# A change to a kernel

A Trainium2 kernel in raw Bass. Each change is traced through the code before it is run; then its result is given, and at the end why.

## The inputs

From the reference program:

~~~python
D_MODEL = 1024
BATCH = 1
SEQ = 512
DEPTH = 1
D_MIX = D_MODEL
D_POOL = D_MIX // 2
POOL_WINDOWS = (2, 4, 8, 16)
N_POOL_GROUPS = len(POOL_WINDOWS)
POOL_GROUP = D_POOL // N_POOL_GROUPS
D_SSM = D_MIX - D_POOL
SSM_GROUP = 16
N_SSM_GROUPS = D_SSM // SSM_GROUP
SSM_STATE = 64
N_DIR = 2
DT_MIN = 0.001
DT_MAX = 0.1
N_EXPERT_GROUPS = 4
EXPERTS_PER_GROUP = 8
TOP_K_IN_GROUP = 2
D_EXPERT = D_MODEL // 4
D_PLE = 256
RMS_EPS = 1e-6
kernel_name = 'hymba_pool_s5_hmoe_block'
F32 = jnp.float32
~~~

The reference program's inputs, by name, type and shape:

~~~text
x: float32 [1, 512, 1024]
p: float32 [1, 1, 512, 256]
g_mix: float32 [1, 1024]
w_in: float32 [1, 1024, 1024]
pool_w: float32 [1, 4, 128, 128]
pool_scale: float32 [1, 512]
ssm_a_re: float32 [1, 2, 32, 64]
ssm_a_im: float32 [1, 2, 32, 64]
ssm_log_dt: float32 [1, 2, 32]
ssm_b_re: float32 [1, 2, 32, 64, 16]
ssm_b_im: float32 [1, 2, 32, 64, 16]
ssm_c_re: float32 [1, 2, 32, 16, 64]
ssm_c_im: float32 [1, 2, 32, 16, 64]
ssm_d: float32 [1, 512]
glu_w: float32 [1, 512, 512]
glu_b: float32 [1, 512]
w_out: float32 [1, 1024, 1024]
g_ffn: float32 [1, 1024]
router_grp_w: float32 [1, 1024, 4]
router_grp_b: float32 [1, 4]
router_exp_w: float32 [1, 4, 1024, 8]
router_exp_b: float32 [1, 4, 8]
exp_w_gate: float32 [1, 4, 8, 1024, 256]
exp_w_up: float32 [1, 4, 8, 1024, 256]
exp_w_down: float32 [1, 4, 8, 256, 1024]
g_ple: float32 [1, 1024]
ple_gate_w: float32 [1, 1024, 1024]
ple_gate_b: float32 [1, 1024]
ple_proj_w: float32 [1, 256, 1024]
g_final: float32 [1024]
~~~

## The kernel

This version passes the check below. Parts that the changes do not touch are left out, as marked.

~~~python
from contextlib import ExitStack
import concourse.bass as bass
import numpy as np
from concourse import mybir
ALU = mybir.AluOpType
ACT = mybir.ActivationFunctionType
AX = mybir.AxisListType
F32 = mybir.dt.float32
I32 = mybir.dt.int32
P = 128
T = 512
DM = 1024
NT = T // P
KC = DM // P
DP = 512
WINDOWS = (2, 4, 8, 16)
PAD = 8
PW_ = T + 2 * PAD
G = 32
CH = 16
NS = 64
# ... lines 22 to 45 left out
def constants():
# ... lines 47 to 50 left out
    for i, w in enumerate(WINDOWS):
# ... lines 52 to 64 left out
C_ID, C_TRI, C_ONE, C_EDGE, C_NUM, C_LOW, C_PAIR, C_HALF, C_PLACE, C_END = (
    0, 128, 256, 384, 448, 480, 488, 496, 497, 625)
def at(t, parts, off, dims):
    p0, p1 = parts
    width = t.shape[1]
    return bass.AP(t, p0 * width + off, [[width, p1 - p0]] + [list(d) for d in dims])
def dr(a, off, dims):
    return bass.AP(a.tensor, off, [list(d) for d in dims])
# ... lines 73 to 78 left out
        self.eng, self.sem, self.n = eng, sem, 0
# ... lines 80 to 85 left out
def build(nc, A, out):
    ctx = ExitStack()
    with ctx:
        def sb(name, width, dt=F32):
            return ctx.enter_context(nc.sbuf_tensor(name, [P, width], dt))
        def sem(name):
            return ctx.enter_context(nc.semaphore(name))
        def scratch(name, shape, dt=F32):
            return nc.dram_tensor(name, shape, dt, kind="Internal").ap()
        ALL = (0, P)
        FWD, BWD = (0, NS), (NS, P)
        ring = sb("ring", 12 * PIECE)
        h = sb("h", NT * DM)
        big = sb("big", KC * DM)
        ut = sb("ut", KC * T)
        moe = sb("moe", 6144)
        zbuf = sb("zbuf", NB * T + 4 * PW_)
        cst = sb("cst", C_END)
        rw = sb("rw", KC * (NG + NE))
        vec = sb("vec", 24 + 28)
# ... lines 106 to 117 left out
        vrow = sb("vrow", P)
        bank = [ctx.enter_context(nc.psum_tensor(f"bank{k}", [P, 512], F32)) for k in range(8)]
        V_MIX, V_FFN, V_PLE, V_POOL, V_D, V_GLU, V_FB = 0, 8, 36, 24, 28, 32, 44
        S_SS, S_RS, S_EPS, S_W1, S_W2, S_SS2, S_RS2, S_SS3, S_RS3, S_SS4, S_RS4, S_HALF, S_WARM = (
# ... lines 122 to 130 left out
        R_X = R_T + 4096
# ... lines 132 to 141 left out
        R_LAM = R_X
# ... lines 143 to 145 left out
        M_WT, M_XO, M_XN = 0, 0, 0
        M_PT, M_PW = 4096, 4096 + 2 * PW_
# ... lines 148 to 151 left out
        for name, n in (("pr", NT * 32), ("pa", 2 * NT * 32), ("px", NT * 32), ("gm", NT), ("d4", NT * 4), ("e4", NT * 4), ("gs", NT), ("gp", NT),
                        ("g1", NT * 4), ("g2", NT), ("goh", NT * 4), ("sel", NT * 8),
                        ("m1", NT), ("q1", NT * 8), ("q2", NT), ("oh1", NT * 8), ("s2", NT * 8), ("m2", NT),
                        ("q3", NT * 8), ("q4", NT), ("oh2", NT * 8), ("df", NT), ("ex", NT), ("dn", NT),
                        ("M1", NT * 32), ("M2", NT * 32), ("MS", NT * 32), ("rk", 2 * NT), ("rk31", NT),
                        ("rh", 2 * NT * 32), ("pm", 2 * NT),
                        ("wb", 2 * NT), ("pb", 2 * NT * 32), ("r1", NT), ("r2", NT), ("e1", NT), ("e2", NT), ("mx", 1)):
            Q[name] = q
            q += n
        assert q <= 4096
        z_d = scratch("z_d", [P, G * NCH])
        k_d = scratch("k_d", [G * CH, 15 * CH])
        v_d = scratch("v_d", [T, DM])
        h_d = scratch("h_d", [T, DM])
        tbl_d = scratch("tbl_d", [T * NE, 1], I32)
        pairs_d = scratch("pairs_d", [4 * T, DM // 2])
        ld_c, ld_small, ld_vec, ld_win0, ld_win1, ld_b, ld_craw, ld_poolw = (
            sem(n) for n in ("ld_c", "ld_small", "ld_vec", "ld_win0", "ld_win1", "ld_b", "ld_craw", "ld_poolw"))
        ld_x = [sem(f"ld_x{t}") for t in range(NT)]
        ld_wout0, ld_wlow, ld_wout1, ld_glu, ld_ppw, ld_wple, ld_fin = (
            sem(n) for n in ("ld_wout0", "ld_wlow", "ld_wout1", "ld_glu", "ld_ppw", "ld_wple", "ld_fin"))
        gu_ready = [sem(f"gu_ready{k}") for k in range(LOADS)]
        down_ready = [sem(f"down_ready{k}") for k in range(LOADS)]
        h_stored, h_back = sem("h_stored"), sem("h_back")
        half_in, x1_done = sem("half_in"), sem("x1_done")
        cmb_ps = sem("cmb_ps")
# ... lines 178 to 186 stand in the diff
        win_ps, zs_done, zs_stored = sem("win_ps"), sem("zs_done"), sem("zs_stored")
        u_ready = [sem(f"u_ready{m}") for m in range(NB)]
        w_built, wt_ps, wt_done, e_ps, e_done = (
            sem(n) for n in ("w_built", "wt_ps", "wt_done", "e_ps", "e_done"))
        cw_built, k_ps, k_done, k_stored, toep_ready, tu_done = (
            sem(n) for n in ("cw_built", "k_ps", "k_done", "k_stored", "toep_ready", "tu_done"))
        zp_ps, zp_done, diff_done, a_ps, a_done, wo0_ps, wo0_sb, wo0_done = (
            sem(n) for n in ("zp_ps", "zp_done", "diff_done", "a_ps", "a_done", "wo0_ps", "wo0_sb", "wo0_done"))
        scan_a, scan_b, xo_fwd, xo_bwd, y_ps, y_even, y_odd, yt_ps = (
            sem(n) for n in ("scan_a", "scan_b", "xo_fwd", "xo_bwd", "y_ps", "y_even", "y_odd", "yt_ps"))
        yd_done, zg_done, glu_ps, gate_done, cat_done, wo1_ps, h_done = (
            sem(n) for n in ("yd_done", "zg_done", "glu_ps", "gate_done", "cat_done", "wo1_ps", "h_done"))
        v_done, log_ps, logit_sb = sem("v_done"), sem("log_ps"), sem("logit_sb")
        v_stored = sem("v_stored")
        d4_done, ex_done, mask_done, rank_ps, place_done, tbl_ps, slot_done, tbl_filled, tbl_set, idx_done = (
            sem(n) for n in ("d4_done", "ex_done", "mask_done", "rank_ps", "place_done", "tbl_ps", "slot_done",
                             "tbl_filled", "tbl_set", "idx_done"))
        ppt_ps, ppt_sb, pp_ps, pp_done = sem("ppt_ps"), sem("ppt_sb"), sem("pp_ps"), sem("pp_done")
        x_zero = sem("x_zero")
        xg_ready = [sem(f"xg_ready{k}") for k in range(XBUF)]
        ys_stored = [sem(f"ys_stored{k}") for k in range(YBUF)]
        xT_ps, xT_sb, gu_ps, sg_sb, hg_sb, hT_ps, hT_sb, dn_ps, dn_sb = (
            sem(n) for n in ("xT_ps", "xT_sb", "gu_ps", "sg_sb", "hg_sb", "hT_ps", "hT_sb", "dn_ps", "dn_sb"))
        o_w, o_tbl, o_idx, o_xg, o_st, o_turn = (sem("o_" + n) for n in ("w", "tbl", "idx", "xg", "st", "turn"))
        moe_done, eps_set = sem("moe_done"), sem("eps_set")
        ld_pairs = [sem(f"ld_pairs{t}") for t in range(NT)]
# ... lines 213 to 215 left out
        ident = at(cst, ALL, C_ID, [[1, P]])
        ident32 = at(cst, (0, 32), C_ID, [[1, 32]])
# ... lines 218 to 220 left out
        K_BANK = (2, 1, 6, 7, 4, 5)
# ... lines 222 to 239 left out
        def place(p):
            i = SPOT[p]
            return ((ring, i * PIECE) if i < 12 else (big, (i - 12) * PIECE) if i < 16 else
                    (zbuf, (i - 16) * PIECE) if i < 18 else (h, (i - 18) * PIECE) if i < 20 else (ut, (i - 20) * PIECE))
        E_RN, E_SG, E_O = 2 * PIECE, 4 * PIECE, 2 * PIECE
        E_PPW, E_PIN, E_PPT = 10 * PIECE, 11 * PIECE, 11 * PIECE + NT * DPLE
        NA = NT - 1
        E_WPLE = (8 * PIECE, 0)
        O_SLOT = 3 * PIECE
        E_S = E_PIN
        M_GF, M_BP = 4096, 5120
        def stores(e):
            return 16 * (e // YBUF + (e % YBUF == 2))
        x_d = A["x"].rearrange("b s d -> (b s) d")
        wg_d = A["exp_w_gate"].rearrange("l g e d f -> (l g e) d f")
        wu_d = A["exp_w_up"].rearrange("l g e d f -> (l g e) d f")
        wd_d = A["exp_w_down"].rearrange("l g e f d -> (l g e) f d")
        out_d = out.rearrange("b s d -> (b s) d")
        block = ctx.enter_context(nc.Block())
        def vcol(c):
            return at(vec, ALL, c, [[1, 1]])
        def lam(k):
            return at(ring, (0, G), R_LAM + k * P, [[1, P]])
        def most(eng):
            return eng.value_load(at(flag, (0, 1), 0, [[1, 1]]), min_val=0, max_val=T)
        def load_piece(eng, e, k, to, done):
            w = (wg_d, wu_d, wd_d)[k]
            eng.dma_start(at(to[0], ALL, to[1], [[1, PIECE]]),
                          w[e].rearrange("(p j) f -> p (j f)", p=P)).then_inc(done, 16)
        def weights(eng, p):
            e, k = p // 3, p % 3
# ... lines 271 to 281 stand in the diff
                                 dr(A[name], d * G * NS * CH, [[CH, NS], [NS * CH, G], [1, CH]])
                                 ).then_inc(ld_b, 16)
            for n, name in enumerate(("ssm_c_re", "ssm_c_im")):
                for d in range(2):
                    sp.dma_start(at(ring, ALL, R_CRAW + n * 4 * P + d * NS, [[P, NB], [1, NS]]),
                                 dr(A[name], d * G * CH * NS, [[NS, P], [GB * CH * NS, NB], [1, NS]])
                                 ).then_inc(ld_craw, 16)
            for n, name in enumerate(("pool_scale", "ssm_d", "glu_b")):
                sp.dma_start(at(vrow, (4 * n, 4 * n + 4), 0, [[1, P]]),
                             dr(A[name], 0, [[P, 4], [1, P]])).then_inc(ld_vec, 16)
            sp.dma_start(at(vec, ALL, V_FFN, [[1, KC]]), dr(A["g_ffn"], 0, [[KC, P], [1, KC]])).then_inc(ld_vec, 16)
# ... lines 293 to 299 stand in the diff
            sp.dma_start(at(rw, ALL, 0, [[NG + NE, KC], [1, NG]]),
                         dr(A["router_grp_w"], 0, [[NG, P], [P * NG, KC], [1, NG]])).then_inc(ld_poolw, 16)
            for g in range(NG):
                sp.dma_start(at(rw, ALL, NG + g * NEG, [[NG + NE, KC], [1, NEG]]),
                             dr(A["router_exp_w"], g * DM * NEG, [[NEG, P], [P * NEG, KC], [1, NEG]])
                             ).then_inc(ld_poolw, 16)
            sp.dma_start(at(rbias, ALL, 0, [[1, NG]]), dr(A["router_grp_b"], 0, [[0, P], [1, NG]])
                         ).then_inc(ld_poolw, 16)
            sp.dma_start(at(rbias, ALL, NG, [[1, NE]]), dr(A["router_exp_b"], 0, [[0, P], [1, NE]])
                         ).then_inc(ld_poolw, 16)
            for m in range(NB):
                sp.wait_ge(zs_done, m + 1)
                for g in range(GB):
                    sp.dma_start(dr(z_d, (m * GB + g) * NCH, [[G * NCH, CH], [CH * G * NCH, L], [1, NCH]]),
                                 at(zbuf, (CH * g, CH * g + CH), Z_SSM + m * T, [[NCH, L], [1, NCH]])
                                 ).then_inc(zs_stored, 16)
                sp.wait_ge(zs_stored, 16 * GB * (m + 1))
                sp.dma_start(at(ring, ALL, R_U + m * T, [[1, T]]),
                             dr(z_d, m * T, [[G * NCH, P], [1, T]])).then_inc(u_ready[m], 16)
            sp.wait_ge(k_ps, 6)
            for c, done in ((2, ld_wout0), (0, ld_wlow)):
                sp.dma_start(at(big, ALL, c * DM, [[DM, 2], [1, DM]]),
                             dr(A["w_out"], c * P * DM, [[DM, P], [P * DM, 2], [1, DM]])).then_inc(done, 16)
            sp.wait_ge(k_done, 6)
            for hh in range(2):
                for row, slot, lag, n in ((0, 1, 8, 7), (CH, 2, 0, 7), (2 * CH, 0, 7, 1)):
                    p0 = hh * NS + row
                    sp.dma_start(dr(k_d, hh * 16 * CH * 15 * CH + lag * CH,
# ... lines 328 to 332 left out
            for s in range(L):
                sp.dma_start(at(ring, (CH * s, CH * s + CH), R_T, [[P, G], [1, P]]),
                             dr(k_d, (L - 1 - s) * CH, [[15 * CH, CH], [CH * 15 * CH, G], [1, P]])
                             ).then_inc(toep_ready, 16)
            sp.wait_ge(zp_ps, NB)
            sp.dma_start(at(big, ALL, 4 * DM, [[DM, 4], [1, DM]]),
                         dr(A["w_out"], 4 * P * DM, [[DM, P], [P * DM, 4], [1, DM]])).then_inc(ld_wout1, 16)
            sp.wait_ge(tu_done, 1)
            sp.dma_start(at(ring, ALL, R_GLU, [[DP, 4], [1, DP]]),
                         dr(A["glu_w"], 0, [[DP, P], [P * DP, 4], [1, DP]])).then_inc(ld_glu, 16)
# ... lines 343 to 366 left out
            for p in range(NPIECE, 3 * NE):
                e, k = AFTER[p] // 3, AFTER[p] % 3
                if AFTER[p] == 34:
                    sp.wait_ge(dn_ps, 11)
                    sp.wait_ge(gu_ps, 12)
                    sp.dma_start(at(ring, ALL, E_PIN, [[DPLE, NT], [1, DPLE]]),
                                 dr(A["p"], 0, [[DPLE, P], [P * DPLE, NT], [1, DPLE]])).then_inc(ld_ppw, 16)
                    sp.dma_start(at(ring, ALL, E_PPW, [[DM, 2], [1, DM]]),
                                 dr(A["ple_proj_w"], 0, [[DM, P], [P * DM, 2], [1, DM]])).then_inc(ld_ppw, 16)
# ... lines 376 to 389 left out
            def load_gate(half, first, n, done):
                sp.dma_start(at(ring, ALL, E_WPLE[half] + first * 512, [[512, n], [1, 512]]),
                             dr(A["ple_gate_w"], first * P * DM + half * 512, [[DM, P], [P * DM, n], [1, 512]])
                             ).then_inc(done, 16)
            def load_pairs(t):
                sp.dma_start(at(big, ALL, t * 2 * DM, [[1, 2 * DM]]),
                             dr(pairs_d, t * P * 2 * DM, [[2 * DM, P], [1, 2 * DM]])).then_inc(ld_pairs[t], 16)
            sp.wait_ge(gu_ps, NE - 5)
            sp.dma_start(at(h, ALL, 0, [[DM, NT], [1, DM]]),
                         dr(h_d, 0, [[DM, P], [P * DM, NT], [1, DM]])).then_inc(h_back, 16)
# ... lines 400 to 410 left out
            load_pairs(3)
            sp.dma_start(at(moe, ALL, M_BP, [[1, DM]]),
                         dr(A["ple_gate_b"], 0, [[0, P], [1, DM]])).then_inc(ld_fin, 16)
            sp.dma_start(at(moe, ALL, M_GF, [[1, DM]]),
                         dr(A["g_final"], 0, [[0, P], [1, DM]])).then_inc(ld_fin, 16)
            for t in range(NT - 1):
                sp.wait_ge(fin_done, t + 1)
                sp.dma_start(out_d[t * P:(t + 1) * P, :], at(ring, ALL, E_O + t * DM, [[1, DM]])
                             ).then_inc(stored, 16)
            t = NT - 1
            for n in range(2):
                sp.wait_ge(fin_done, NT + n)
                sp.dma_start(out_d[t * P:(t + 1) * P, n * 512:(n + 1) * 512],
                             at(ring, ALL, E_O + t * DM + n * 512, [[1, 512]])).then_inc(stored, 16)
            sp.wait_ge(stored, 16 * (NT + 1))
        @block.scalar
        def _(act):
            def copy(o, i, signal):
                act.activation(o, i, ACT.Copy).then_inc(signal, 1)
            def mean_root(src, junk, ss, t, done):
                act.activation(junk, src, ACT.Square, accum_out=at(small, ALL, ss + t, [[1, 1]])).then_inc(done, 1)
            def warm(k, function=ACT.Sqrt):
                act.activation(at(small, ALL, S_WARM + k, [[1, 1]]), at(small, ALL, S_EPS, [[1, 1]]), function)
            def take(j, gain):
                act.activation(at(ut, ALL, j * T, [[1, T]]), bank[j][:, :], ACT.Copy, scale=vcol(gain + j)
                               ).then_inc(ut_done, 1)
# ... lines 437 to 451 stand in the diff
            def x_root(t):
                act.wait_ge(ss_done, t + 1)
# ... lines 454 to 475 stand in the diff
            def zs_out(m):
                act.wait_ge(win_ps, m + 1)
                copy(at(zbuf, ALL, Z_SSM + m * T, [[1, NCH], [NCH, L]]),
                     at(bank[m % 2], ALL, 0, [[L, NCH], [1, L]]), zs_done)
            zs_out(0)
            act.wait_ge(pow_done, 1)
            for ri in range(2):
                pw = R_PW + ri * 9 * G
# ... lines 484 to 490 stand in the diff
            act.activation(at(vec, ALL, V_POOL, [[1, 28]]), bank[6][:, 0:28], ACT.Copy).then_inc(c_done, 1)
            def wt_out(b, hb):
                act.wait_ge(wt_ps, 2 * b + hb + 1)
                if b >= 2:
                    act.wait_ge(e_ps, b - 1)
                for ri in range(2):
                    copy(at(moe, ALL, M_WT + (b % 2) * 2048 + ri * 1024 + hb * 512, [[1, 512]]),
                         bank[B_WT + ri][:, :], wt_done)
            def e_out(b):
                act.wait_ge(e_ps, b + 1)
                src = bank[E_BANK[b]]
                copy(at(ring, FWD, R_X + 64 + b * GB, [[1, GB], [64, NCH]]),
                     at(src, FWD, 0, [[NCH, GB], [1, NCH]]), e_done)
                copy(at(ring, BWD, R_X + 64 * NCH + b * GB, [[1, GB], [-64, NCH]]),
                     at(src, BWD, 0, [[NCH, GB], [1, NCH]]), e_done)
            def zp_out(i):
                act.wait_ge(zp_ps, i + 1)
                copy(at(zbuf, ALL, Z_POOL + ZP_ORDER[i] * PW_ + PAD, [[1, T]]), bank[i % 2][:, :], zp_done)
            def xo_out(c):
                a, b = XO_CUT[c:c + 2]
                act.wait_ge(scan_b, b - 2)
                copy(at(moe, FWD, M_XO + a, [[NCH, 2 * G], [1, b - a]]),
                     at(ring, FWD, R_X + 64 * a, [[1, 2 * G], [64, b - a]]), xo_fwd)
                if b < NCH:
                    copy(at(moe, BWD, M_XO + NCH - b, [[NCH, 2 * G], [1, b - a]]),
                         at(ring, BWD, R_X + 64 * (b - 1), [[1, 2 * G], [-64, b - a]]), xo_bwd)
# ... lines 517 to 536 left out
            for k in range(6):
                n = 3 * 9 * CH if k < 5 else 9 * CH
                act.wait_ge(k_ps, k + 1)
                copy(at(ring, ALL, R_K + k * 27 * CH, [[1, n]]), bank[K_BANK[k]][:, 0:n], k_done)
            def a_out(i):
                m = ZP_ORDER[i]
                act.wait_ge(a_ps, i + 1)
                act.activation(at(ut, ALL, m * T, [[1, T]]), bank[P_BANK[i]][:, :], ACT.Copy, scale=vcol(V_POOL + m)
# ... lines 545 to 551 left out
            def wo0_out(n):
                act.wait_ge(wo0_ps, n + 1)
                least(act, wo0_done, n - 1)
                copy(at(moe, ALL, M_PT + (n % 2) * 512, [[1, 512]]), bank[A_BANK[n % 3]][:, :], wo0_sb)
# ... lines 556 to 565 left out
            for b in (0, 2):
                act.wait_ge(y_ps, b + 1)
                copy(*y_split(b), y_even)
            for i, m in enumerate(M_ORDER):
# ... lines 570 to 580 left out
            def scaled_rows(t):
                act.wait_ge(rstd_done, NT + t + 1)
                act.activation(at(zbuf, ALL, t * DM, [[1, P], [P, KC]]), at(h, ALL, t * DM, [[KC, P], [1, KC]]),
                               ACT.Copy, scale=at(small, ALL, S_RS2 + t, [[1, 1]])).then_inc(v_done, 1)
            for t in range(NA):
# ... lines 586 to 588 left out
                act.activation(at(small, ALL, S_RS2 + t, [[1, 1]]), at(small, ALL, S_SS2 + t, [[1, 1]]), ACT.Sqrt,
                               bias=at(small, ALL, S_EPS, [[1, 1]]), scale=1.0 / DM).then_inc(rms_root, 1)
# ... lines 591 to 598 left out
            act.activation(at(small, ALL, S_RS2 + t, [[1, 1]]), at(small, ALL, S_SS2 + t, [[1, 1]]), ACT.Sqrt,
                           bias=at(small, ALL, S_HALF, [[1, 1]]), scale=1.0 / DM).then_inc(rms_root, 1)
            scaled_rows(t)
            warm(5, ACT.Exp)
            act.wait_ge(d4_done, 1)
            act.activation(at(moe, ALL, Q["e4"], [[1, NT * 4]]), at(moe, ALL, Q["d4"], [[1, NT * 4]]), ACT.Exp
                           ).then_inc(ex_done, 1)
            act.wait_ge(d4_done, 2)
            act.activation(at(moe, ALL, Q["ex"], [[1, NT]]), at(moe, ALL, Q["df"], [[1, NT]]), ACT.Exp
# ... lines 608 to 614 left out
            def y_out(e):
                act.wait_ge(dn_ps, e + 1)
                least(act, ys_stored[e % YBUF], stores(e))
                copy(at(moe, ALL, M_Y + e % YBUF * 512, [[1, 512]]), bank[4 + e % 2][:, :], dn_sb)
            def p_rows_out():
                act.wait_ge(ppt_ps, 2)
                for j in range(2):
                    copy(at(ring, ALL, E_PPT + j * T, [[1, T]]), bank[PP_BANK[j]][:, :], ppt_sb)
                copy(at(ring, ALL, E_S, [[1, T]]), bank[7][:, :], ppt_sb)
            def pp_out(n):
                act.wait_ge(pp_ps, n + 1)
                copy(at(zbuf, ALL, n * 512, [[1, 512]]), bank[PP_BANK[n % 2]][:, :], pp_done)
# ... lines 627 to 640 left out
            with act.If(most(act) > CAP):
                act.wait_ge(dn_sb, NE)
                with act.Fori(1, ROUNDS) as r:
                    with act.Fori(0, NE) as e:
# ... lines 645 to 650 left out
                        copy(at(moe, ALL, M_Y, [[1, 512]]), bank[4][:, :], dn_sb)
# ... lines 652 to 654 left out
            def root(ss, rs, junk, t, count):
                mean_root(at(h, ALL, t * DM, [[1, DM]]), at(ring, ALL, junk + t * DM, [[1, DM]]), ss, t, ss_done)
                act.wait_ge(ss_done, NT + count)
                act.activation(at(small, ALL, rs + t, [[1, 1]]), at(small, ALL, ss + t, [[1, 1]]), ACT.Sqrt,
                               bias=at(small, ALL, S_EPS, [[1, 1]]), scale=1.0 / DM).then_inc(rms_root, 1)
# ... lines 660 to 677 left out
                sigmoid(2 * t + 1)
                warm(2 + t)
                if t == 0:
                    norm3(NT - 1)
                norm4(t)
            sigmoid(2 * NT - 2)
            square_half(2 * NT - 2, S_HALF)
            sigmoid(2 * NT - 1)
            warm(2 + NT)
            square_half(2 * NT - 1, S_SS4 + NT - 1)
            act.wait_ge(ss_done, 4 * NT + 1)
            act.wait_ge(half_root, 2)
            act.activation(at(small, ALL, S_RS4 + NT - 1, [[1, 1]]), at(small, ALL, S_SS4 + NT - 1, [[1, 1]]), ACT.Sqrt,
                           bias=at(small, ALL, S_HALF, [[1, 1]]), scale=1.0 / DM).then_inc(rms_root, 1)
        @block.vector
        def _(dve):
            own = Chain(dve, dve_step)
            def tt(o, a, b, op):
                return dve.tensor_tensor(o, a, b, op)
            def seq(ins):
                own.do(ins)
                own.settle()
            def inverse(col, n, count):
                dve.wait_ge(rms_root, count)
                o = at(small, ALL, col, [[1, n]])
# ... lines 703 to 718 stand in the diff
            seq(dve.scalar_tensor_tensor(lam(5), lam(6), -TP1, lam(5), ALU.mult, ALU.add))
# ... lines 720 to 726 stand in the diff
            for first in (0, KC // 2):
                normalise(moe, M_XN, NT - 1, S_RS, first, KC // 2).then_inc(xn_done, 1)
            seq(tt(lam(10), are, are, ALU.mult))
            seq(tt(lam(11), aim, aim, ALU.mult))
            seq(tt(lam(10), lam(10), lam(11), ALU.add))
            seq(dve.reciprocal(lam(10), lam(10)))
# ... lines 733 to 739 stand in the diff
            seq(tt(lam(6), lam(5), are, ALU.mult))
            seq(tt(lam(7), lam(13), aim, ALU.mult))
            seq(tt(lam(6), lam(6), lam(7), ALU.add))
            seq(tt(lam(14), lam(6), lam(10), ALU.mult))
            seq(tt(lam(6), lam(13), are, ALU.mult))
            seq(tt(lam(7), lam(5), aim, ALU.mult))
            seq(tt(lam(6), lam(6), lam(7), ALU.subtract))
            tt(lam(15), lam(6), lam(10), ALU.mult).then_inc(lam_done, 1)
            def grid(off, dims):
                return at(ring, ALL, off, dims)
            dve.wait_ge(lam_ps, 1)
            pr, pi = R_PW, R_PW + 9 * G
            own.do(dve.tensor_copy(grid(R_PW + G, [[9 * G, 2], [1, G]]), at(bank[7], ALL, 0, [[G, 2], [1, G]])))
            own.do(dve.memset(grid(pr, [[1, G]]), 1.0))
            own.do(dve.memset(grid(pi, [[1, G]]), 0.0))
            for lo, n in ((1, 1), (1, 2), (1, 4)):
                by = lo + n - 1
                rng, cst_ = [[G, n], [1, G]], [[0, n], [1, G]]
                src_r, src_i = grid(pr + lo * G, rng), grid(pi + lo * G, rng)
                by_r, by_i = grid(pr + by * G, cst_), grid(pi + by * G, cst_)
                dst_r, dst_i = grid(pr + (by + 1) * G, rng), grid(pi + (by + 1) * G, rng)
                tmp_r, tmp_i = grid(R_TMP, rng), grid(R_TMP + n * G, rng)
                own.settle()
                own.do(tt(dst_r, src_r, by_r, ALU.mult))
                own.do(tt(tmp_r, src_i, by_i, ALU.mult))
                own.do(tt(dst_i, src_r, by_i, ALU.mult))
# ... lines 766 to 829 left out
            own.do(dve.memset(at(big, FWD, B_KB + CH, kb), 0.0))
            own.do(dve.memset(at(big, BWD, B_KB, kb), 0.0))
            own.settle()
            own.do(dve.tensor_copy(at(big, FWD, B_KB, kb), at(ring, FWD, R_BB, bb)))
            own.do(dve.tensor_copy(at(big, BWD, B_KB + CH, kb), at(ring, BWD, R_BB, bb)))
            own.settle()
            dve.tensor_copy(at(big, ALL, B_KB + 2 * CH, kb), grid(R_BB, bb)).then_inc(kb_done, 1)
# ... lines 837 to 862 left out
            for i, m in enumerate(M_ORDER):
# ... lines 864 to 874 left out
            def norm(t):
                inverse(S_RS2 + t, 1, NT + 1 + t)
            def turned(t):
                least(dve, log_ps, t - 1)
                for n in range(2):
                    dve.wait_ge(turned_ps, KC + 1 + (t if t < NA else NA + n))
                    tt(at(moe, ALL, M_XG + t % 2 * DM + n * 512, [[P, 4], [1, P]]),
                       at(bank[H_BANK[t] + n], ALL, 0, [[P, 4], [1, P]]),
                       at(vec, ALL, V_FB + 4 * n, [[1, 4], [0, P]]), ALU.mult).then_inc(ut_done, 1)
# ... lines 884 to 890 left out
            def cv(off, dims):
                return at(cst, ALL, off, dims)
# ... lines 893 to 1011 left out
            def x_out(k, signal, rows=0):
                for n in range(2):
                    if rows:
                        dve.wait_ge(xT_ps, rows - 1 + n)
                    tt(at(moe, ALL, M_XT + k * DM + n * 512, [[P, 4], [1, P]]), at(bank[n * 6], ALL, 0, [[P, 4], [1, P]]),
                       at(vec, ALL, V_FFN + 4 * n, [[1, 4], [0, P]]), ALU.mult).then_inc(signal, 1)
# ... lines 1018 to 1024 left out
            def tokens(o, table, done):
                dve.tensor_scalar(o, table, 1, None, ALU.logical_shift_right).then_inc(done, 1)
            def half_rows(o, table, done):
                dve.tensor_scalar(o, table, 2.0, cv(C_HALF, [[1, 1]]), ALU.mult, ALU.add).then_inc(done, 1)
            dve.wait_ge(tbl_ps, 1)
            seq(dve.tensor_scalar(at(tblw, ALL, 0, [[1, NE]]), bank[6][:, 0:NE], float(EMPTY), None, ALU.add))
            for n, parts in enumerate(((0, CAP), (CAP, P))):
                tokens(at(gidx_all, parts, 0, [[1, NE // 2]]), at(tblw, parts, n, [[2, NE // 2]]), idx_done)
            half_rows(at(sidx_all, ALL, 0, [[1, NE]]), at(tblw, ALL, 0, [[1, NE]]), idx_done)
            def hidden(src, signal):
                for j in range(2):
                    tt(at(vrow, (j * CAP, j * CAP + CAP), 0, [[1, P]]), at(moe, (0, CAP), M_SG + j, [[2, P]]),
# ... lines 1037 to 1093 left out
            def combine(t):
# ... lines 1095 to 1097 left out
                for n in range(2):
                    hv = at(h, ALL, t * DM + n * 512, [[1, 512]])
                    for k, col in enumerate((S_W1, S_W2)):
                        dve.scalar_tensor_tensor(hv, at(big, ALL, t * 2 * DM + k * DM + n * 512, [[1, 512]]),
# ... lines 1102 to 1107 left out
            def turned_g_ple(t):
                for n in range(2):
                    dve.wait_ge(turned_ps, KC + 1 + NT + 2 * t + n + 1)
                    tt(at(ut, ALL, 4 * n * T + t * P, [[T, 4], [1, P]]), at(bank[2 * t + n], ALL, 0, [[P, 4], [1, P]]),
                       at(vec, ALL, V_PLE + 4 * n, [[1, 4], [0, P]]), ALU.mult).then_inc(ut_done, 1)
# ... lines 1113 to 1126 left out
            def final(t):
                inverse(S_RS4 + t, 1, NT + ROOT4[t])
                scaled(t, 0, DM).then_inc(fin_done, 1)
            for t in range(2):
                combine(t)
                turned_g_ple(t)
                inverse(S_RS3 + t, 1, NT + ROOT3[t])
            combine(2)
            inverse(S_RS3 + 2, 1, NT + ROOT3[2])
            dve.wait_ge(ld_fin, 32)
            for t in range(NT - 1):
# ... lines 1138 to 1141 left out
                if t == 0:
                    combine(NT - 1)
                    inverse(S_RS3 + NT - 1, 1, NT + ROOT3[NT - 1])
# ... lines 1145 to 1154 left out
            inverse(S_RS4 + NT - 1, 1, NT + ROOT4[NT - 1])
# ... lines 1156 to 1158 left out
        def _(pool):
# ... lines 1160 to 1165 left out
            pool.dma_start(dr(tbl_d, 0, [[P, P], [1, P]]), fill[:, :]).then_inc(tbl_filled, 16)
            pool.wait_ge(ld_c, 16)
            own.do(pool.tensor_copy(pair_i[:, :], at(cst, ALL, C_PAIR, [[1, 2 * NT]])))
# ... lines 1169 to 1172 left out
            pool.wait_ge(c_done, 2)
# ... lines 1174 to 1201 left out
            for step, i in enumerate(ZP_ORDER):
# ... lines 1203 to 1205 left out
                src, base, n, k = zbuf, z, 1, 0
                own.settle()
                while n < w:
                    width = PW_ - 2 * n + 1
                    dst = M_PT + k * PW_
                    seq(pool.tensor_tensor(at(moe, ALL, dst, [[1, width]]), at(src, ALL, base, [[1, width]]),
                                           at(src, ALL, base + n, [[1, width]]), ALU.add))
                    src, base, n, k = moe, dst, 2 * n, 1 - k
                mean = M_PT + k * PW_
                seq(pool.tensor_scalar(at(moe, ALL, mean, [[1, T]]), at(moe, ALL, base + PAD - w // 2, [[1, T]]),
                                       1.0 / w, None, ALU.mult))
                for side in range(2):
                    ev = at(moe, ALL, mean + side * (T - PAD), [[1, PAD]])
                    own.do(pool.tensor_tensor(ev, ev, at(cst, ALL, C_EDGE + (2 * i + side) * PAD, [[1, PAD]]),
# ... lines 1220 to 1230 left out
            for t in range(NT):
                pool.wait_ge(h_done, 2 * (t + 1))
                pool.dma_start(dr(h_d, t * P * DM, [[DM, P], [1, DM]]), at(h, ALL, t * DM, [[1, DM]])
                               ).then_inc(h_stored, 16)
                pool.wait_ge(v_done, t + 1)
                pool.dma_start(dr(v_d, t * P * DM, [[DM, P], [1, DM]]), at(zbuf, ALL, t * DM, [[1, DM]])
# ... lines 1237 to 1244 left out
            def rows_in(k, index, done):
                pool.indirect_dma_start(at(moe, ALL, M_XG + k * DM, [[1, DM]]), None, v_d,
                                        bass.IndirectOffsetOnAxis(ap=index, axis=0),
                                        bounds_check=T - 1, oob_is_err=False).then_inc(done, 16)
            def rows_out(k, index, done):
                pool.indirect_dma_start(pairs, bass.IndirectOffsetOnAxis(ap=index, axis=0),
                                        at(moe, ALL, M_Y + k * 512, [[1, 512]]), None,
                                        bounds_check=4 * T - 1, oob_is_err=False).then_inc(done, 16)
# ... lines 1253 to 1277 left out
            with pool.If(most(pool) > CAP):
# ... lines 1279 to 1284 left out
                with pool.Fori(1, ROUNDS) as r:
                    with pool.Fori(0, NE) as e:
# ... lines 1287 to 1292 left out
                        for k in range(2):
                            pool.dma_start(at(tblw, (k * CAP, (k + 1) * CAP), 0, [[1, NE]]),
                                           dr(tbl_d, place, [[NE, CAP], [1, NE]])).then_inc(o_tbl, 16)
                        pool.wait_ge(o_idx, both)
                        note(0)
                        rows_in(0, gidx_o[:, 0:1], o_xg)
                        pool.wait_ge(dn_sb, count)
                        note(1)
                        rows_out(0, sidx_o[:, 0:1], o_st)
                        pool.wait_ge(o_st, dma16)
                        note(2).then_inc(o_turn, 1)
            with pool.Else():
                pass
            pool.memset(at(fill, (0, 1), 12, [[1, 1]]), 0).then_inc(moe_done, 1)
            for n in range(2 * (NT - 1)):
                sg, hv = at(ring, ALL, E_SG + n * 512, [[1, 512]]), at(h, ALL, n * 512, [[1, 512]])
                pool.wait_ge(gate_sb, n + 1)
                seq(pool.tensor_tensor(sg, sg, at(zbuf, ALL, n * 512, [[1, 512]]), ALU.mult))
                pool.tensor_tensor(hv, hv, sg, ALU.add).then_inc(gated, 1)
        @block.tensor
        def _(pe):
            def mm(o, a, b, start, stop, loose=False):
                return pe.matmul(o, a, b, start=start, stop=stop, skip_group_check=loose)
            def rv(off, n, parts=ALL):
                return at(ring, parts, off, [[1, n]])
            def win(m, dst, col, between=None):
                order = (1, 3, 5, 7, 0, 2, 4, 6)
                for j in order:
                    if between and j == order[4]:
                        between()
                    last = mm(bank[dst][:, :], at(big, ALL, col + j * DP + m * P, [[1, P]]),
# ... lines 1324 to 1335 stand in the diff
                        last.then_inc(turned_ps, 1)
            def lam_turned():
                pe.wait_ge(lam_done, 1)
                pe.wait_ge(ut_done, KC)
                for k, src in enumerate((12, 13, 14, 15)):
                    last = pe.transpose(bank[7][:, k * G:(k + 1) * G], lam(src), ident32)
                last.then_inc(lam_ps, 1)
# ... lines 1343 to 1349 stand in the diff
            last.then_inc(win_ps, 1)
            pe.wait_ge(ld_craw, 64)
            pe.wait_ge(ld_vec, 96)
            for ri in range(2):
                for m in range(NB):
                    pe.transpose(bank[4 + ri][:, m * P:(m + 1) * P], rv(R_CRAW + ri * 512 + m * P, P), ident)
            pe.transpose(bank[6][:, 0:28], at(vrow, (0, 28), 0, [[1, P]]), at(cst, (0, 28), C_ID, [[1, 28]])
                         ).then_inc(c_ps, 1)
            def z_ssm(m, between=None):
                least(pe, zs_done, m - 1)
                win(m, m % 2, 0, between).then_inc(win_ps, 1)
            def z_pool(i, between=None):
                pe.wait_ge(ld_win1, 16)
                if i < 2:
                    pe.wait_ge(zs_done, i + 3)
                else:
                    pe.wait_ge(zp_done, i - 1)
                if i == 3:
                    pe.wait_ge(k_done, 2)
                win(ZP_ORDER[i], i % 2, KC * DP, between).then_inc(zp_ps, 1)
            def end_states(b):
                pe.wait_ge(wt_done, 4 * (b + 1))
                pe.wait_ge(u_ready[b], 16)
                least(pe, e_done, min(4 * b, 8))
                if b == 3:
                    pe.wait_ge(wt_done, 4 * NB)
# ... lines 1376 to 1390 left out
            pe.wait_ge(c_done, 3)
# ... lines 1392 to 1408 left out
            for pos in range(16):
                dst, col = bank[K_BANK[pos // 3]], pos % 3 * 9 * CH
                for hh in range(2):
                    g = hh * 16 + pos
                    for k, c_off in enumerate((R_CW, R_CWN)):
                        last = mm(dst[hh * NS:(hh + 1) * NS, col:col + 9 * CH],
                                  at(big, ALL, B_KB + (k * G + g) * KB, [[1, NS]]),
# ... lines 1416 to 1425 left out
            def wout(n, dst, chunks):
                t, half = n // 2, n % 2
                for c in chunks:
                    if n == 0 and c >= 4:
                        pe.wait_ge(cat_done, c - 3)
                    last = mm(bank[dst][:, :], at(ut, ALL, c * T + t * P, [[1, P]]),
                              at(big, ALL, c * DM + half * 512, [[1, 512]]), c == chunks[0], c == chunks[-1])
# ... lines 1433 to 1436 left out
            def wout0_part(n, chunks):
                t, half = n // 2, n % 2
                for c in chunks:
                    got = mm(bank[A_BANK[n]][:, :], at(ut, ALL, c * T + t * P, [[1, P]]),
                             at(big, ALL, c * DM + half * 512, [[1, 512]]), c == 3, c == 0, True)
# ... lines 1442 to 1461 left out
            def chunk_rows(b, hh):
                return bank[Y_BANK[b]][hh * NS:(hh + 1) * NS, :]
# ... lines 1464 to 1470 left out
            def y_rows(b):
                for k in range(4):
                    for ri, c_off in enumerate((R_CW, R_CWN)):
# ... lines 1474 to 1479 left out
            def y_turned(m):
# ... lines 1481 to 1483 left out
                parts = (hh * NS, (hh + 1) * NS)
                for s in range(L):
                    last = pe.transpose(bank[YT_BANK[m]][:, s * NCH:(s + 1) * NCH],
                                        at(ring, parts, R_Y + half * 2 * T + s * P, [[1, P]]),
                                        at(cst, parts, C_ID + hh * NS, [[1, NS]]))
# ... lines 1489 to 1501 left out
            for m in range(NB):
                for i, c in enumerate(M_ORDER):
                    if m == 0:
                        pe.wait_ge(zg_done, i + 1)
                    last = mm(bank[G_BANK[m]][:, :], rv(R_GLU + c * DP + m * P, P), rv(R_ZG + c * T, T),
# ... lines 1507 to 1528 left out
            def rank(part):
                pe.wait_ge(mask_done, part + 1)
                if part == 0:
                    mm(bank[5][:, 0:NA * NE], at(cst, ALL, C_TRI, [[1, P]]), at(moe, ALL, Q["MS"], [[1, NA * NE]]),
                       True, False, True)
                    mm(bank[5][:, 0:NT * NE], at(cst, ALL, C_ONE, [[1, P]]), at(moe, ALL, Q["px"], [[1, NT * NE]]),
                       False, False, True)
                    got = mm(bank[5][:, NT * NE:(NT + 1) * NE], at(cst, ALL, C_ONE, [[1, P]]),
                             at(moe, ALL, Q["px"] + NA * NE, [[1, NE]]), False, False, True)
                else:
                    mm(bank[5][:, NA * NE:NT * NE], at(cst, ALL, C_TRI, [[1, P]]), at(moe, ALL, Q["MS"] + NA * NE, [[1, NE]]),
                       False, False, True)
                    got = mm(bank[5][:, NT * NE:(NT + 1) * NE], at(cst, ALL, C_ONE, [[1, P]]),
# ... lines 1542 to 1609 left out
            def gate_up(k, odd, gate_w, up_w, dst, rows=0, between=None):
                for j in range(KC):
# ... lines 1612 to 1615 left out
                    for n, w in enumerate((gate_w, up_w)):
                        last = mm(bank[dst][n * CAP:(n + 1) * CAP, 0:DE],
# ... lines 1618 to 1620 left out
            def h_rows():
                return pe.transpose(bank[3][:, 0:P], vrow[:, :], ident)
            def down(k, w, dst):
                for j in range(2):
                    for n in range(2):
                        last = mm(bank[dst][n * CAP:(n + 1) * CAP, :], at(moe, ALL, M_HT + k * P + j * CAP, [[1, CAP]]),
# ... lines 1627 to 1719 left out
_INS = ["x", "p", "g_mix", "w_in", "pool_w", "pool_scale", "ssm_a_re", "ssm_a_im", "ssm_log_dt", "ssm_b_re",
# ... lines 1721 to 1723 left out
def kernel(**inputs):
# ... lines 1725 to 1729 left out
    given["consts"] = constants()
# ... lines 1731 to 1738 left out
~~~

## The check

Each version is built for the chip and then run in the instruction-level simulator with its race detector on. The run must end, and the outputs must be finite and agree with the reference within bounds. A version can fail by a data race, a semaphore race, a deadlock, NaN or inf, wrong values, a read of memory that it has not written, or a refusal by the build. The simulator fills memory that was never written with NaN and refuses most reads of bytes that still belong to an earlier tile.

## Change 1, to the kernel above

~~~diff
--- before.py
+++ after.py
@@ -178,9 +178,9 @@
         dve_step, pool_step = sem("dve_step"), sem("pool_step")
         ss_done, rms_root, rstd_done, turned_ps, ut_done = (
             sem(n) for n in ("ss_done", "rms_root", "rstd_done", "turned_ps", "ut_done"))
-        xn_done = sem("xn_done")
-        c_ps, c_done, lam_dt, ld_dt, lam_red, lam_sin, lam_done, lam_ps = (
-            sem(n) for n in ("c_ps", "c_done", "lam_dt", "ld_dt", "lam_red", "lam_sin",
+        xn_done, ld_winb = sem("xn_done"), sem("ld_winb")
+        c_ps, c_done, early, ld_dt, lam_red, lam_sin, lam_done, lam_ps = (
+            sem(n) for n in ("c_ps", "c_done", "early", "ld_dt", "lam_red", "lam_sin",
                              "lam_done", "lam_ps"))
         ld_gain, kb_done = sem("ld_gain"), sem("kb_done")
         pow_done, pin_done = sem("pow_done"), sem("pin_done")
@@ -271,11 +271,13 @@
             load_piece(eng, e, k, place(p), gu_ready[e % LOADS] if k < 2 else down_ready[e % LOADS])
         @block.sync
         def _(sp):
-            sp.dma_start(cst[:, :], A["consts"]).then_inc(ld_c, 16)
             for t in range(NT):
                 sp.dma_start(at(h, ALL, t * DM, [[1, DM]]), x_d[t * P:(t + 1) * P, :]).then_inc(ld_x[t], 16)
-            sp.dma_start(at(big, ALL, 0, [[DP, KC], [1, DP]]),
-                         dr(A["w_in"], DP, [[KC * DM, P], [DM, KC], [1, DP]])).then_inc(ld_win0, 16)
+                if t == 1:
+                    sp.dma_start(cst[:, :], A["consts"]).then_inc(ld_c, 16)
+            for j, done in ((0, ld_win0), (KC // 2, ld_winb)):
+                sp.dma_start(at(big, ALL, j * DP, [[DP, KC // 2], [1, DP]]),
+                             dr(A["w_in"], DP + j * P * DM, [[DM, P], [P * DM, KC // 2], [1, DP]])).then_inc(done, 16)
             for n, name in enumerate(("ssm_b_re", "ssm_b_im")):
                 for d in range(2):
                     sp.dma_start(at(ring, (d * NS, d * NS + NS), R_BRAW + n * G * CH, [[CH, G], [1, CH]]),
@@ -293,7 +295,7 @@
             sp.dma_start(at(vrow, (12, 20), 0, [[1, P]]), dr(A["g_ple"], 0, [[P, KC], [1, P]])).then_inc(ld_vec, 16)
             sp.dma_start(at(vrow, (20, 28), 0, [[1, P]]), dr(A["g_ffn"], 0, [[P, KC], [1, P]])).then_inc(ld_vec, 16)
             sp.dma_start(at(big, ALL, KC * DP, [[DP, KC], [1, DP]]),
-                         dr(A["w_in"], 0, [[KC * DM, P], [DM, KC], [1, DP]])).then_inc(ld_win1, 16)
+                         dr(A["w_in"], 0, [[DM, P], [P * DM, KC], [1, DP]])).then_inc(ld_win1, 16)
             sp.wait_ge(turned_ps, KC)
             sp.dma_start(at(moe, ALL, M_PW, [[P, 4], [1, P]]),
                          dr(A["pool_w"], 0, [[P, P], [P * P, 4], [1, P]])).then_inc(ld_poolw, 16)
@@ -437,15 +439,13 @@
             for d in range(2):
                 act.dma_start(at(ring, (0, G), R_LAM + 2 * P + d, [[1, 1]]),
                               dr(A["ssm_log_dt"], d * G, [[1, G], [1, 1]])).then_inc(ld_dt, 16)
-            for n, name in enumerate(("ssm_a_re", "ssm_a_im")):
-                act.dma_start(at(ring, (0, G), R_LAM + n * P, [[NS, 2], [1, NS]]),
-                              dr(A[name], 0, [[NS, G], [G * NS, 2], [1, NS]])).then_inc(ld_small, 16)
-            act.dma_start(at(vec, ALL, V_MIX, [[1, KC]]), dr(A["g_mix"], 0, [[KC, P], [1, KC]])).then_inc(ld_gain, 16)
+            act.dma_start(at(ring, (0, G), R_LAM, [[NS, 2], [1, NS]]),
+                          dr(A["ssm_a_re"], 0, [[NS, G], [G * NS, 2], [1, NS]])).then_inc(ld_dt, 16)
+            act.dma_start(at(ring, (0, G), R_LAM + P, [[NS, 2], [1, NS]]),
+                          dr(A["ssm_a_im"], 0, [[NS, G], [G * NS, 2], [1, NS]])).then_inc(ld_small, 16)
+            act.dma_start(at(vrow, (32, 32 + KC), 0, [[1, P]]), dr(A["g_mix"], 0, [[P, KC], [1, P]])).then_inc(ld_gain, 16)
             act.wait_ge(eps_set, 1)
             warm(0, ACT.Exp)
-            act.wait_ge(ld_dt, 32)
-            act.activation(at(ring, (0, G), R_LAM + 2 * P + 2, [[1, 2]]), at(ring, (0, G), R_LAM + 2 * P, [[1, 2]]),
-                           ACT.Exp).then_inc(lam_dt, 1)
             def x_squares(t):
                 act.wait_ge(ld_x[t], 16)
                 mean_root(at(h, ALL, t * DM, [[1, DM]]), at(moe, ALL, M_XN + t * DM, [[1, DM]]), S_SS, t, ss_done)
@@ -454,22 +454,26 @@
                 act.activation(at(small, ALL, S_RS + t, [[1, 1]]), at(small, ALL, S_SS + t, [[1, 1]]), ACT.Sqrt,
                                bias=at(small, ALL, S_EPS, [[1, 1]]), scale=1.0 / DM).then_inc(rms_root, 1)
             x_squares(0)
-            act.wait_ge(ld_small, 32)
-            act.wait_ge(lam_dt, 1)
+            act.wait_ge(ld_dt, 48)
+            act.activation(at(ring, (0, G), R_LAM + 2 * P + 2, [[1, 2]]), at(ring, (0, G), R_LAM + 2 * P, [[1, 2]]),
+                           ACT.Exp).then_inc(early, 1)
+            act.wait_ge(early, 1)
             for d in range(2):
                 act.activation(at(ring, (0, G), R_LAM + 4 * P + d * NS, [[1, NS]]),
                                at(ring, (0, G), R_LAM + d * NS, [[1, NS]]), ACT.Exp,
-                               scale=at(ring, (0, G), R_LAM + 2 * P + 2 + d, [[1, 1]])).then_inc(lam_dt, 1)
+                               scale=at(ring, (0, G), R_LAM + 2 * P + 2 + d, [[1, 1]])).then_inc(early, 1)
             warm(1, ACT.Sqrt)
             x_root(0)
             for t in range(1, NT):
                 x_squares(t)
                 x_root(t)
+            act.wait_ge(c_ps, 1)
+            copy(at(vec, ALL, V_MIX, [[1, KC]]), at(bank[7], ALL, (NT - 1) * P, [[1, KC]]), early)
             warm(2, ACT.Sin)
             act.wait_ge(lam_red, 1)
             act.activation(lam(8), lam(7), ACT.Sin).then_inc(lam_sin, 1)
             act.activation(lam(9), lam(7), ACT.Sin, scale=0.5).then_inc(lam_sin, 1)
-            act.wait_ge(ld_gain, 16)
+            act.wait_ge(early, 4)
             for j in range(KC):
                 act.wait_ge(turned_ps, j + 1)
                 take(j, V_MIX)
@@ -484,7 +488,7 @@
                 copy(at(bank[B_PIN], FWD, ri * L * G, [[G, L], [1, G]]),
                      at(ring, FWD, pw + 7 * G, [[-G, L], [1, G]]), pin_done)
                 copy(at(bank[B_PIN], BWD, ri * L * G, [[1, L * G]]), at(ring, BWD, pw, [[1, L * G]]), pin_done)
-            act.wait_ge(c_ps, 1)
+            act.wait_ge(c_ps, 2)
             act.activation(at(ring, ALL, R_CL, [[1, 512]]), bank[4][:, :], ACT.Copy).then_inc(c_done, 1)
             act.activation(at(ring, ALL, R_CL + 512, [[1, 512]]), bank[5][:, :], ACT.Copy, scale=-1.0
                            ).then_inc(c_done, 1)
@@ -703,16 +707,18 @@
                 dve.reciprocal(o, o).then_inc(rstd_done, 1)
                 dve.wait_ge(rstd_done, count)
             def normalise(dst, base, t, col, first=0, n=KC):
-                return dve.tensor_scalar(at(dst, ALL, base + t * DM + first * P, [[1, P], [P, n]]),
-                                         at(h, ALL, t * DM + first, [[KC, P], [1, n]]),
+                return dve.tensor_scalar(at(dst, ALL, base + t * DM + first * P, [[1, n * P]]),
+                                         at(h, ALL, t * DM + first * P, [[1, n * P]]),
                                          at(small, ALL, col + t, [[1, 1]]), None, ALU.mult)
             dve.memset(at(small, ALL, S_EPS, [[1, 1]]), EPS).then_inc(eps_set, 1)
             gdn = [[NS, 2], [1, NS]]
             are, aim, dt = lam(0), lam(1), at(ring, (0, G), R_LAM + 2 * P + 2, [[1, 2], [0, NS]])
             def lam3(k):
                 return at(ring, (0, G), R_LAM + k * P, gdn)
-            dve.wait_ge(ld_small, 32)
-            dve.wait_ge(lam_dt, 1)
+            inverse(S_RS, 1, 1)
+            normalise(moe, M_XN, 0, S_RS).then_inc(xn_done, 1)
+            dve.wait_ge(ld_small, 16)
+            dve.wait_ge(early, 1)
             seq(tt(lam3(5), lam3(1), dt, ALU.mult))
             seq(dve.tensor_scalar(lam(6), lam(5), 1.0 / TWO_PI, ROUND, ALU.mult, ALU.add))
             seq(dve.tensor_scalar(lam(6), lam(6), ROUND, None, ALU.subtract))
@@ -720,7 +726,7 @@
             seq(dve.scalar_tensor_tensor(lam(5), lam(6), -TP2, lam(5), ALU.mult, ALU.add))
             seq(dve.scalar_tensor_tensor(lam(5), lam(6), -TP3, lam(5), ALU.mult, ALU.add))
             dve.tensor_scalar(lam(7), lam(5), PI_LO, -PI_LO, ALU.min, ALU.max).then_inc(lam_red, 1)
-            for t in range(NT):
+            for t in range(1, NT):
                 inverse(S_RS + t, 1, t + 1)
                 if t < NT - 1:
                     normalise(moe, M_XN, t, S_RS).then_inc(xn_done, 1)
@@ -733,7 +739,7 @@
             dve.wait_ge(lam_sin, 2)
             seq(tt(lam(9), lam(9), lam(9), ALU.mult))
             seq(dve.tensor_scalar(lam(9), lam(9), -2.0, 1.0, ALU.mult, ALU.add))
-            dve.wait_ge(lam_dt, 3)
+            dve.wait_ge(early, 3)
             seq(tt(lam(12), lam(4), lam(9), ALU.mult))
             seq(tt(lam(13), lam(4), lam(8), ALU.mult))
             seq(dve.tensor_scalar(lam(5), lam(12), 1.0, None, ALU.subtract))
@@ -1324,12 +1330,16 @@
                               at(ut, ALL, j * T, [[1, T]]), j == order[0], j == order[-1])
                 return last
             pe.wait_ge(ld_c, 16)
+            pe.wait_ge(ld_gain, 16)
+            pe.transpose(bank[7][:, (NT - 1) * P:(NT - 1) * P + KC], at(vrow, (32, 32 + KC), 0, [[1, P]]),
+                         at(cst, (32, 32 + KC), C_ID + 32, [[1, KC]])).then_inc(c_ps, 1)
             for t in range(NT):
                 for j in range(KC):
                     if j == 0:
                         pe.wait_ge(xn_done, t + 1)
                     elif t == NT - 1 and j == KC // 2:
                         pe.wait_ge(xn_done, NT + 1)
+                        pe.wait_ge(early, 4)
                     last = pe.transpose(bank[j][:, t * P:(t + 1) * P], at(moe, ALL, M_XN + t * DM + j * P, [[1, P]]),
                                         ident)
                     if t == NT - 1:
@@ -1343,7 +1353,9 @@
             pe.wait_ge(ld_win0, 16)
             for j in range(KC):
                 pe.wait_ge(ut_done, j + 1)
-                if j == KC - 2:
+                if j == KC // 2:
+                    pe.wait_ge(ld_winb, 16)
+                if j == KC // 2 + 1:
                     lam_turned()
                 last = mm(bank[0][:, :], at(big, ALL, j * DP, [[1, P]]), at(ut, ALL, j * T, [[1, T]]),
                           j == 0, j == KC - 1)
~~~

### Trace

1. The hunks in order.
 - Semaphores: `ld_winb` is added and `lam_dt` becomes `early`.
 - Sync DMAs: `cst` now loads after x tile 1. `w_in` goes to `big` in two halves (`ld_win0`, `ld_winb`) with row order j*P+p.
 - `ld_win1`: the same row order.
 - Act DMAs: `a_re` moves to `ld_dt`, `a_im` stays on `ld_small`, and `g_mix` goes to `vrow` rows 32..39.
 - Act compute: the first Exp moves after `x_squares(0)`. A copy from bank 7 columns 384..391 to `vec` columns 0..7 makes `early` 4.
 - Act: the later `c_ps` wait becomes 2.
 - Vector: `normalise` becomes contiguous, tile 0 moves ahead of the lambda work, and waits are renumbered.
 - PE: a gain transpose into bank 7, a wait on `early` 4, a wait on `ld_winb`, and `lam_turned` at j=5.

2. Does the contraction still pair the right elements? `normalise` copies h column c to XN column c. The transpose of `M_XN + t*DM + j*P` puts model column j*128+p on partition p. The weight access `DP + j*P*DM, [[DM, P], [P*DM, 4], [1, DP]]` gives row (j0+jj)*128+p in slot j0+jj. For j=5, p=3 both sides name 643. The pool half starts at 0 with eight chunks and the same rule. The largest row is 7*128+127 = 1023, so both loads stay in bounds.

3. Does the gain follow? `[[P, KC], [1, P]]` puts g_mix[j*128+p] at `vrow` row 32+j, column p. The transpose gives bank 7 partition p, column 384+j. The copy puts it in `vec` column `V_MIX + j`, which `take(j, V_MIX)` reads. For j=5, p=3 this is again 643. The later FFN path's expert rows keep their own `[[KC, P], [1, KC]]` view in `scaled_rows` and do not use this column order.

4. Is the small transpose legal? Input and identity both start at partition 32 with eight rows. `C_ID + 32` on partitions 32..39 selects an 8x8 identity block. The output is 128 by 8 fp32, inside one bank. The Trainium skill's tensor engine page allows row tiles starting at 32. `vrow` has 128 rows, and the visible `ld_vec` writes end at row 28, so they do not touch the gain. Rows 32..39 come from the Act DMA and `pe.wait_ge(ld_gain, 16)` covers them. The identity is covered by `ld_c`. The Act reader waits `c_ps` 1.

5. Do the renumbered semaphores reach their values?
 - `ld_dt` receives two log_dt DMAs and `a_re`, so 48, and the wait asks for all 48. That avoids the partial count a shared DMA semaphore would give.
 - `ld_small` receives 16 from `a_im`, and Vector waits 16.
 - `early` is raised only by Act: 1 after the dt Exp, 3 after the two scaled Exps, 4 after the copy.
 - Vector's `early` 1 covers dt. It also covers `are`, because Act had waited `ld_dt` 48 before that Exp.
 - `early` 3 covers lam(4).
 - `c_ps` is raised by PE twice, at the gain transpose and at the bank 6 transpose. Waits 1 and 2 match those.
 - `ld_vec` still has six visible increments, 96.

6. Is there a cycle? The PE gain transpose needs only DMAs. Act reaches `x_root(0)` after `ld_dt` and its own `early` 1. Vector's `inverse(S_RS, 1, 1)` needs `rms_root` 1, then goes on to `lam_red`. Act's copy needs only `c_ps` 1, and only afterwards does Act wait `lam_red`. PE's `early` 4 at t=3, j=4 therefore waits on nothing later in PE. `lam_turned` at j=5 waits `lam_done` and `ut_done` 8. Act raises the latter from transposes all issued before the projection, and `lam_done` needs `lam_sin`, `early` 3 and `rms_root` 4, all from earlier Act work. No cycle is found.

7. Run `xn_done` by hand. Tile 0 gives 1, tiles 1 and 2 give 3, and the two halves of tile 3 give 4 and 5. PE waits 1, 2, 3, 4, then `NT + 1` = 5 at j=4. The halves write XN columns 0..511 and 512..1023, exactly chunks 0..3 and 4..7. The Square's junk write into the same XN tile precedes `rms_root` through `ss_done`, so the normalised write comes after it.

8. Are the weight halves present when read? Chunks 0..3 follow `ld_win0`, and chunk 4 waits `ld_winb` 16 in the first projection. Later `win` calls use odd chunks first, but come after that wait in PE order. `z_pool` has `ld_win1`.

9. Can PE destroy the gain before Act copies it? PE writes bank 7 at j=7: columns 0..127, 128..255 and 256..383 for t=0..2, then 384..511 for t=3. Only the last overlaps the gain, and it follows `early` 4, raised by the copy's completion. A transpose's flags clear written bits, not data, and nothing accumulates on the gain. No bytes are lost.

10. Is bank 7 itself protected? The copy is issued after `x_root(NT - 1)`. PE's j=7 transposes for t=0..2 have no wait on it. After `rms_root` 3, Vector must normalise tile 2 and PE must issue seven transposes before its j=7. Meanwhile Act does `x_squares(3)`, a root and the copy. Both chains are a little over a microsecond, so the read and a write may coincide. The PSUM page calls two engines in one bank and quadrant at once a collision even at disjoint columns. This is therefore a real exposure, possible rather than certain. Whether it counts as a failure turns on whether a checker works by bank or by bytes. By bytes it is clean.

11. Are the scale operands ready? `act.wait_ge(early, 4)` precedes every `take`, which closes the same-engine read after write on `vec`. Act's scale from dt follows `act.wait_ge(early, 1)` in the same manner. The moved `cst` load is still fenced by the `ld_c` waits of PE and Pool.

12. Weighing: layouts, counts and byte ordering all close. The riskiest access is the Act read of bank 7 columns 384..391. Its byte hazard is closed by `pe.wait_ge(early, 4)`, while same-bank timing against t=0..2 stays open. The likelier forecast is a pass, with a bank conflict as the main alternative.

Verdict before the run: it passes the check (chance of passing: 66 in 100).

### Result

The version failed with a data race.

~~~text
PsumBankConflict: PSUM bank conflict (core 0): Activation READ(bank7) and the earlier PE WRITE(bank7) both use PSUM bank 7, partitions 0-31, and nothing orders them: the earlier instruction is PE instruction #9 and engine Activation is only synchronized with PE instructions through #1.
Prior Instruction I-2840 :  PE Matmult out=[dt.float32@bank7_set:[[512, 128], [1, 128]]] in=[dt.float32@cst_set:[[625, 128], [1, 128]], dt.float32@moe_set+896:[[6144, 128], [1, 128]]] start_tensor_calc=True stop_tensor_calc=True is_transpose=True tile_size=(128, 128) tile_position=(0, 0) 
Current Instruction I-439 : ACT Activation wait:S[c_ps]>=1 out=[dt.float32@vec_set:[[52, 128], [1, 8]]] in=[dt.float32@bank7_set+384:[[512, 128], [1, 8]], 0, 1, 0] func=ActivationFunctionType.Copy  update:S[early]++1
~~~

## Trying a fix

Step 10 found this. PE instruction #9 is the t=0, j=7 transpose (input offset 896 = 7*128); the Act copy at bank 7 column 384 is ordered only after #1, the gain transpose, through `c_ps`. `early` 4 must precede the first bank 7 write.

~~~diff
--- before.py
+++ after.py
@@ -468,6 +468,7 @@
                 x_squares(t)
                 x_root(t)
-            act.wait_ge(c_ps, 1)
-            copy(at(vec, ALL, V_MIX, [[1, KC]]), at(bank[7], ALL, (NT - 1) * P, [[1, KC]]), early)
+                if t == 1:
+                    act.wait_ge(c_ps, 1)
+                    copy(at(vec, ALL, V_MIX, [[1, KC]]), at(bank[7], ALL, (NT - 1) * P, [[1, KC]]), early)
             warm(2, ACT.Sin)
             act.wait_ge(lam_red, 1)
@@ -1340,4 +1341,5 @@
                     elif t == NT - 1 and j == KC // 2:
                         pe.wait_ge(xn_done, NT + 1)
+                    elif t == 0 and j == KC - 1:
                         pe.wait_ge(early, 4)
                     last = pe.transpose(bank[j][:, t * P:(t + 1) * P], at(moe, ALL, M_XN + t * DM + j * P, [[1, P]]),
~~~

Every tile transpose into bank 7 now follows the completed gain copy. No cycle arises: the copy needs `c_ps` 1, raised before the PE loop, and Act work that needs no tile transpose. Moving the copy behind `x_root(1)` lets PE pass the wait without tiles 2 and 3; it still raises `early` from 3 to 4. The remaining risk is a second fault hidden behind this one, perhaps in left-out lines, so a pass is likely. Chance of passing: 85 in 100.

The patched version passed the check.

The run confirms that the ordered version passes the check; it was not run on a chip. The patch cures the fault: the first tile transpose into `bank[7]` waits for the copy. The bank 7 write that `early` 4 must precede is the first one after the gain transpose, not the gain transpose itself. Of the tile transposes, only the one at t=0, j=7 gains a wait on Act's tile 1 square and root; those of tiles 1 to 3 already had it through `xn_done` 2, which follows `rms_root` 2. Neither hunk was tested alone, and the order itself rests on the PE wait.

## Why change 1 failed

The rule that decides the case is in the Trainium skill's PSUM page: order between two engines is owed per bank and 32-partition quadrant, not per byte, so disjoint columns do not excuse a missing wait.

Before the change, `g_mix` went by DMA straight into `vec`, so Act read no `bank[7]` columns for the gain. Its first read there, `take(7, V_MIX)`, followed `turned_ps`, which PE raises only at the last tile.

On a chip the copied gain could be wrong if the accesses coincide, because a colliding read mostly returns wrong data (not run).

The trace in hindsight. Step 10 found the pair and cited the right rule, then softened it with "By bytes it is clean", allowing that the checker might work by bytes, and step 12 forecast a pass all the same. The stated check fails a version for a data race, so "possible rather than certain" on timing gave no reason to forecast a pass: the wait is missing from the code whatever the timing.

Step 9 holds for the bytes stored in `bank[7]`; it does not settle what Act's read returns. Step 10 argued mainly from tile 2's timing, while the pair reported is tile 0's. Comparing the first PE write to `bank[7]` after the gain transpose with Act's only wait on PE before the copy, `c_ps` 1, and seeing that PE has no wait on the copy before that write, would have settled it without any timing.

To carry over. For every pair of accesses by two engines to one PSUM bank and quadrant, two reads included, check that a wait orders one after the completion of the other, in either direction and whatever the columns. Where a read comes before later writes, as the gain copy does in the patch, its completion must be waited on before the first of them to that bank and quadrant, not merely before the write that reuses the same columns.
